# A change to a kernel

A Trainium2 kernel in raw Bass. Each change is traced through the code before it is run; then its result is given, and at the end why.

## The inputs

From the reference program:

~~~python
D_MODEL = 1024
BATCH = 1
SEQ = 256
DEPTH = 1
CHUNK = 64
CONV_WIDTH = 512
CONV_GROUPS = 8
CONV_TAPS = 3
N_HEADS = 8
HEAD_DIM = 64
ATTN_WIDTH = N_HEADS * HEAD_DIM
D_FF = 4 * D_MODEL
Q_BLOCK = 128
N_MOD = 6
EPS = 1e-6
IN_COLS = 3 * CONV_WIDTH + 3 * ATTN_WIDTH + 2 * D_MODEL
CONV_CH = 256
CONV_WIDTH_2 = 31
N_Q_HEADS = 12
N_KV_HEADS = 4
Q_PER_KV = N_Q_HEADS // N_KV_HEADS
NSA_WIDTH = N_Q_HEADS * HEAD_DIM
MIX_WIDTH = CONV_CH + NSA_WIDTH
KV_WIDTH = N_KV_HEADS * HEAD_DIM
CMP_LEN = 32
CMP_STRIDE = 16
CMP_HIDDEN = 256
SEL_BLOCK = 64
SEL_TOPK = 8
WINDOW = 512
Q_BLOCK_2 = 64
N_BRANCH = 3
FORCED_BONUS = 1000.0
D_FF_2 = -(-8 * D_MODEL // (3 * 256)) * 256
IN_COLS_2 = 2 * CONV_CH + NSA_WIDTH + 6 * KV_WIDTH + N_BRANCH * N_Q_HEADS
_drawn_inputs = setup_inputs
def setup_inputs(seed=0):
    out = dict(first_inputs(seed))
    for name, value in second_inputs(seed + 1).items():
        if name != "x":
            out[name + "_2"] = value
    return out
def setup_inputs(seed=0):
    import zlib
    import numpy as np
    out = dict(_drawn_inputs(seed))
    spreads = {}
    factors = {'b_ada': 3.136,
     'conv_b_2': 8.0,
     'conv_ln_g_2': 3.736,
     'conv_ln_b_2': 26.869,
     'cmp_k_pe_2': 48.864,
     'cmp_v_pe_2': 3.433}
    for name, (base, spread) in spreads.items():
        noise = np.random.default_rng([zlib.crc32(name.encode()), seed]).standard_normal(out[name].shape)
        drawn = base * np.exp(spread * noise) if base else spread * noise
        out[name] = jnp.asarray(drawn.astype(out[name].dtype))
    for name, factor in factors.items():
        out[name] = (out[name] * factor).astype(out[name].dtype)
    return out
~~~

## The kernel

This version passes the check below. Parts that the changes do not touch are left out, as marked.

~~~python
import math
import numpy as np
import concourse.bass as bass
from concourse import mybir
ALU = mybir.AluOpType
ACT = mybir.ActivationFunctionType
AX = mybir.AxisListType
F32 = mybir.dt.float32
F32R = mybir.dt.float32r
I32 = mybir.dt.int32
P = 128
CHUNK_COLS = 256
CHUNK_TILES = 8
N_RAW = 4
N_SPLIT = 3
# ... lines 16 to 28 left out
class Queues:
    def __init__(self, semaphores):
        self.sem = semaphores
# ... lines 32 to 34 left out
    def put(self, engine, issue, waits=(), signal=True):
        for sem, value in flat(waits):
# ... lines 37 to 43 left out
        sem = self.sem[engine]
        self.items[engine].append(lambda e: issue(e).then_inc(sem, 1))
        return (sem, self.count[engine])
    def load(self, engine, out, in_, sem, total, waits=()):
        self.put(engine, lambda e: e.dma_start(out, in_).then_inc(sem, 16), waits, signal=False)
        return (sem, total)
    def matmul(self, out, stationary, moving, start, stop, waits=(), signal=False):
        return self.put("pe", lambda e: e.matmul(out, stationary, moving, start=start, stop=stop,
                                                 skip_group_check=True), waits, signal)
    def transpose(self, out, in_, identity, waits=(), signal=False):
        return self.put("pe", lambda e: e.transpose(out, in_, identity), waits, signal)
    def act(self, out, in_, func, waits=(), scale=1.0, bias=None, accum=None):
        if bias is None:
            if accum is None:
                return self.put("act", lambda e: e.activation(out, in_, func, scale=scale), waits)
            return self.put("act", lambda e: e.activation(out, in_, func, scale=scale,
                                                          accum_out=accum), waits)
        if accum is None:
            return self.put("act", lambda e: e.activation(out, in_, func, scale=scale, bias=bias), waits)
        return self.put("act", lambda e: e.activation(out, in_, func, scale=scale, bias=bias,
                                                      accum_out=accum), waits)
    def tt(self, out, a, b, op, waits=(), engine="dve"):
        return self.put(engine, lambda e: e.tensor_tensor(out, a, b, op), waits)
    def ts(self, out, a, s1, op1, s2=None, op2=None, waits=(), engine="dve"):
        if op2 is None:
            return self.put(engine, lambda e: e.tensor_scalar(out, a, s1, None, op1), waits)
        return self.put(engine, lambda e: e.tensor_scalar(out, a, s1, s2, op1, op2), waits)
    def stt(self, out, a, s, b, op1, op2, waits=()):
        return self.put("dve", lambda e: e.scalar_tensor_tensor(out=out, in0=a, scalar=s, in1=b,
                                                                op0=op1, op1=op2), waits)
    def copy(self, out, in_, waits=(), engine="dve"):
        return self.put(engine, lambda e: e.tensor_copy(out, in_), waits)
    def recip(self, out, in_, waits=()):
        return self.put("dve", lambda e: e.reciprocal(out, in_), waits)
    def reduce(self, out, in_, op, waits=(), negate=False):
        return self.put("dve", lambda e: e.tensor_reduce(out, in_, AX.X, op, negate=negate), waits)
    def scan(self, out, a, b, initial, op1, op2, waits=()):
        return self.put("dve", lambda e: e.tensor_tensor_scan(out, a, b, initial, op1, op2), waits)
    def memset(self, out, value, waits=(), engine="dve"):
        return self.put(engine, lambda e: e.memset(out, value), waits)
def flat(waits):
    if waits is None:
# ... lines 86 to 91 left out
        self.hi, self.lo = hi, lo
        self.ready = [None] * tiles
class WeightStream:
    def __init__(self, q, raw, raw_sem, hi, lo):
        self.q, self.raw, self.raw_sem, self.hi, self.lo = q, raw, raw_sem, hi, lo
# ... lines 97 to 99 left out
        self.landed, self.raw_free, self.parts, self.split_free = [], [], [], []
    def add(self, source, split=True, use=None):
        rows, cols = source.shape
        assert rows % P == 0 and rows // P * cols <= CHUNK_TILES * CHUNK_COLS
        self.plan.append((source, use or split))
    def raw_view(self, n):
# ... lines 106 to 112 stand in the diff
                waits = self.raw_free[n - N_RAW] if n >= N_RAW else None
                source = self.plan[n][0].rearrange("(k p) c -> p k c", p=P)
                self.landed.append(self.q.load("sp", self.raw_view(n), source, self.raw_sem[n % N_RAW],
                                               16 * (n // N_RAW + 1), waits))
                self.raw_free.append(None)
# ... lines 118 to 123 stand in the diff
                    self.raw_free[n] = split(self.raw_view(n), self.landed[n])
                    if self.raw_free[n] is None:
                        return
                    self.parts.append(None)
                elif split:
                    slot = self.n_split % N_SPLIT
                    free = self.split_free[self.n_split - N_SPLIT] if self.n_split >= N_SPLIT else None
                    if self.n_split >= N_SPLIT and free is None:
                        return
                    kt, cols = source.shape[0] // P, source.shape[1]
                    hi = self.hi[slot][:, 0:kt * cols]
                    lo = self.lo[slot][:, 0:kt * cols]
                    raw = self.raw[n % N_RAW][:, 0:kt * cols]
                    t_hi = self.q.act(hi, raw, ACT.Copy, [self.landed[n], free])
                    t_lo = self.q.tt(lo, raw, hi.bitcast(F32), ALU.subtract, [t_hi, self.landed[n], free])
                    self.raw_free[n] = t_lo
                    shape = "p (k c) -> p k c"
                    self.parts.append((hi.rearrange(shape, k=kt), lo.rearrange(shape, k=kt),
                                       t_hi, t_lo, self.n_split))
                    self.n_split += 1
                    self.split_free.append(None)
                else:
                    self.parts.append(None)
                self.split += 1
                continue
            return
    def products(self, n):
        return sum(not callable(use) for _, use in self.plan[self.used:n])
    def next(self):
        self.ahead()
        while callable(self.plan[self.used][1]):
            self.used += 1
        self.used += 1
        return self.used - 1
    def done(self, n, ticket):
        if self.parts[n] is None:
            self.raw_free[n] = ticket
        else:
            self.split_free[self.parts[n][4]] = ticket
def build(nc, a, out):
    T, D = a["x"].shape[1], a["x"].shape[2]
    TT = T // P
    DT = D // P
# ... lines 167 to 169 left out
    HD = 64
# ... lines 171 to 173 left out
    CH2 = a["conv_b_2"].shape[1]
    TAPS2 = a["conv_w_2"].shape[1]
    KV = 4
    KVW = KV * HD
    QH = (a["w_out_2"].shape[1] - CH2) // HD
    PER_KV = QH // KV
    FF2 = a["w_down_2"].shape[1]
    CMP_LEN, CMP_HID = a["cmp_k_w1_2"].shape[1], a["cmp_k_w1_2"].shape[3]
    STRIDE = CMP_LEN // 2
    N_CHUNKS = T // STRIDE
    N_CMP = N_CHUNKS - 1
    assert T // 64 <= 8 and T <= 512
    INV_SQRT = HD ** -0.5
# ... lines 187 to 189 left out
    with fixed:
        def sem(name):
            return fixed.enter_context(nc.semaphore(name))
        def alloc(stack, name, shape, dt=F32):
            return stack.enter_context(nc.sbuf_tensor(name, shape, dt))
        q = Queues({name: sem("done_" + name) for name in ("sp", "pe", "act", "dve", "pool")})
        bank = [fixed.enter_context(nc.psum_tensor(f"bank{i}", [P, 512], F32)) for i in range(8)]
        bank_readers = [None] * 8
        SUMS = 3
# ... lines 199 to 201 left out
        stream = WeightStream(q, raw, [sem(f"raw_landed{i}") for i in range(N_RAW)], w_hi, w_lo)
        x_T = alloc(fixed, "x_T", [P, DT, T])
        act_hi = alloc(fixed, "act_hi", [P, DT, T], F32R)
        act_lo = alloc(fixed, "act_lo", [P, DT, T], F32R)
        wide = [alloc(fixed, f"wide{i}", [P, DT, T]) for i in range(3)]
        rms = alloc(fixed, "rms", [P, T])
        rstd = alloc(fixed, "rstd", [P, T])
        ident = alloc(fixed, "ident", [P, P])
# ... lines 210 to 212 left out
        rows = {0: [], 1: []}
# ... lines 214 to 229 left out
        row_tile = [alloc(fixed, f"row_tile{i}", [P, P]) for i in range(2)]
        col_tile = [alloc(fixed, f"col_tile{i}", [P, P]) for i in range(2)]
        def cols(name, first, n):
            part, at = row_at[name]
            return col_tile[part][:, at + first:at + first + n]
        mod_acc = [alloc(fixed, f"mod_acc{i}", [P, D]) for i in range(2)]
        mod = alloc(fixed, "mod", [P, 6 * DT])
        scale1 = alloc(fixed, "scale1", [P, DT])
        scale2 = alloc(fixed, "scale2", [P, DT])
        gain1 = alloc(fixed, "gain1", [P, DT])
        gain2 = alloc(fixed, "gain2", [P, DT])
# ... lines 241 to 253 left out
        at = 0
# ... lines 255 to 259 left out
        ADA_TILES = CHUNK_TILES * CHUNK_COLS // D
        ADA_CHUNKS = DT // ADA_TILES
# ... lines 262 to 282 left out
        SHIFT1, SCALE1, GATE1, SHIFT2, SCALE2, GATE2 = range(6)
# ... lines 284 to 308 left out
        at = 0
# ... lines 310 to 313 left out
        in2_order = ("cu", "cv", "q0", "ks", "g", "kw", "vs", "vw", "q1", "kc", "w1k0", "w1k1", "q2",
                     "vc", "w1v0", "w1v1")
        FIRST_HEAD_AFTER = in2_order.index("kw")
# ... lines 317 to 328 left out
        for s in columns("w_out_2", 0, D):
            stream.add(s)
        for c in range(0, FF2, CHUNK_COLS):
            for base in (0, FF2):
                for s in columns("w_gate_up_2", base + c, CHUNK_COLS):
# ... lines 334 to 348 stand in the diff
        ident_ready = q.put("pool", lambda e: e.affine_select(
            out=ident[:], in_=ident[:], compare_op=ALU.not_equal, fill=1.0, base=0,
            pattern=[[-1, P]], channel_multiplier=1), t)
        ones_ready = q.memset(ones[:], 1.0)
# ... lines 353 to 363 left out
                out=m, in_=m, compare_op=ALU.is_gt, fill=0.0, base=0,
                pattern=[[1, P]], channel_multiplier=-1), t)
        main_ring = [0, 1, 2]
        ring_pos = [0]
# ... lines 368 to 395 stand in the diff
                t = q.matmul(bank[b][:, k:k + 1], acc[:, k * P:(k + 1) * P], ones[:, 0:1], True, True,
                             [mod_chunk[v], ones_ready, bank_readers[b]], signal=(k == DT - 1))
            mod_acc_readers[v % 2], mod_acc_busy[v % 2] = t, False
            bank_readers[b] = q.tt(mod[:, v * DT:(v + 1) * DT], bank[b][:, 0:DT], cols("b_ada", v * DT, DT),
                                   ALU.add, [t, cols_ready])
            mod_vector[v] = bank_readers[b]
            return bank_readers[b]
# ... lines 403 to 409 left out
        def split_tiles(act, k, n, source, ready, free=None):
            t_hi = q.act(act.hi[:, k:k + n, :], source, ACT.Copy, [ready, free])
            t_lo = q.tt(act.lo[:, k:k + n, :], source, act.hi[:, k:k + n, :].bitcast(F32),
                        ALU.subtract, [t_hi, ready, free])
            for i in range(k, k + n):
                act.ready[i] = [t_hi, t_lo]
            return [t_hi, t_lo]
        squares = wide[2]
        pending_sums = []
        sums_done = [None]
# ... lines 420 to 435 stand in the diff
                      scale=1.0 / width, bias=eps[:, 0:1])
            bank_readers[SUMS] = t
            return q.recip(rstd[:], rms[:], [t, free])
        def preload(func):
# ... lines 440 to 464 stand in the diff
                for tt_ in range(TT):
# ... lines 466 to 481 stand in the diff
            v_nat = alloc(phase, "v_nat", [P, TT, ATTN])
            c_gate = alloc(phase, "c_gate", [P, CT, T])
            b_gate = alloc(phase, "b_gate", [P, CT, T])
            padded = alloc(phase, "padded", [P, CT, T + 2])
# ... lines 486 to 502 left out
            def stick_scores(h):
# ... lines 504 to 507 left out
                free = head.get(h - 2)
                t1 = q.act(beta[h % 2][:], bank[b][:, 0:3 * P], ACT.Sigmoid, [t, free], scale=INV_SQRT)
                t2 = q.act(nbeta[h % 2][:], bank[b][:, 0:3 * P], ACT.Sigmoid, [t, free], scale=-INV_SQRT)
# ... lines 511 to 592 left out
            for i in range(DT // 2):
                b = next_bank()
                t = product(b, mixed)
                s2 = slice(2 * i, 2 * i + 2)
# ... lines 597 to 600 left out
            for i in range(DT // 2):
                b = next_bank()
                t = product(b, heads_o)
                s2 = slice(2 * i, 2 * i + 2)
# ... lines 605 to 608 left out
                merged_ready = split_tiles(act, 2 * i, 2, gates[1][:, s2, :], t, act_free[0])
                between()
            t = q.ts(scale2[:], mod[:, SCALE2 * DT:(SCALE2 + 1) * DT], 1.0, ALU.add, waits=mod_vector[SCALE2])
            t2 = q.tt(scale2[:], scale2[:], cols("g_pre_mlp", 0, DT), ALU.mult, t)
# ... lines 613 to 647 stand in the diff
            hidden = Split(alloc(phase, "hidden_hi", [P, FT, T], F32R), alloc(phase, "hidden_lo", [P, FT, T], F32R), FT)
# ... lines 649 to 656 stand in the diff
                t = q.tt(r, r, r, ALU.mult, t)
                relu_free[i % 4] = split_tiles(hidden, 2 * i, 2, r, t)
# ... lines 659 to 674 stand in the diff
            q2 = alloc(phase, "q2", [HD, QH, T])
            keys = {n: alloc(phase, n + "_T", [HD, KV, T]) for n in ("ks", "kw")}
            vals = {n: alloc(phase, n + "_nat", [P, TT, KVW]) for n in ("vs", "vw")}
            gate = alloc(phase, "gate", [P, TT, 3 * QH])
            bias = alloc(phase, "bias", [P, QH, 3 * P])
# ... lines 680 to 691 left out
            C_ROWS = C_HEADS * N_CMP
# ... lines 693 to 697 left out
            free = mlp_done
            conv_u = wide[0][:, 0:CT2, :]
            conv_s = wide[0][:, CT2:2 * CT2, :]
# ... lines 701 to 707 left out
            N_WINDOWS = (KV + 1) * N_CHUNKS - 1
# ... lines 709 to 725 left out
            dist_c_ready = q.ts(dist_c[:], dist_ci[:], -0.5 * (CMP_LEN - 1), ALU.add, waits=[t, free])
# ... lines 727 to 741 left out
            cmp_zeros = q.memset(cmp_in[:, :, KV, :], 0.0, free, engine="pool")
            pad2_ready = q.memset(conv_pad[:, :, 0:PAD], 0.0, act.ready[DT - 1], engine="pool")
            ready = {}
            conv_done = [None] * CT2
# ... lines 746 to 752 stand in the diff
                    if eng == "dve":
                        t = q.stt(conv_acc[:, j, :], conv_pad[:, j, k:k + T], tap, conv_acc[:, j, :],
                                  ALU.mult, ALU.add, t)
                    else:
                        tmp = conv_tmp[:, k % 2, :]
                        tm = q.ts(tmp, conv_pad[:, j, k:k + T], tap, ALU.mult, waits=t if k > 2 else None, engine=eng)
# ... lines 759 to 767 left out
            def pair_tokens(name):
                waits = [ready[name], cmp_zeros, ready.get("cmp_in_free")]
                out_ = []
                for g in range(KV):
                    src = cmp_raw[g % 2 * HD:(g % 2 + 1) * HD, g // 2, :].rearrange(
                        "p (c l two) -> p two l c", two=2, l=STRIDE // 2)
                    for par in range(2):
                        o = cmp_in[par * HD:(par + 1) * HD, :, g, :]
                        if par:
                            out_.append(q.act(o, src[:, par], ACT.Copy, waits))
                        else:
# ... lines 779 to 785 stand in the diff
                src = stream.raw_view(c)
                dst = bank[SUMS][0:N_WINDOWS, 0:CMP_HID]
                for j in range(CHUNK_TILES):
                    first = half == 0 and j == 0
                    flat_in = cmp_in[:, j].rearrange("p g c -> p (g c)")
                    t = q.matmul(dst, flat_in[:, half:half + N_WINDOWS], src[:, j, :], first,
                                 half == 1 and j == CHUNK_TILES - 1,
                                 [stream.landed[c], ready["cmp_in"], bank_readers[SUMS] if first else None],
                                 signal=(j == CHUNK_TILES - 1))
# ... lines 795 to 799 left out
            def cmp_hidden():
# ... lines 801 to 805 left out
                src = bank[b][:, 0:2 * P].rearrange("p (m g c) -> p m g c", m=2, c=N_CHUNKS)
# ... lines 807 to 818 left out
            def cmp_values():
# ... lines 820 to 829 left out
                for h in range(QH):
                    g, i = h // PER_KV, h % C_HEADS
                    t2 = q.ts(vc_own[:, h, :], bank[b][0:C_ROWS, g * HD:(g + 1) * HD], own_rows[:, i:i + 1],
                              ALU.mult, waits=[t, own_ready])
                ready["vc"] = bank_readers[b] = t2
            def cmp_scores():
# ... lines 836 to 851 left out
                t = q.ts(stat_c[:], stat_c[:], MASK_LIMIT, ALU.max, waits=t)
# ... lines 853 to 855 left out
                t = q.ts(stat_c[:], stat_c[:], 1e-30, ALU.max, waits=t)
# ... lines 857 to 871 left out
            def conv_norm_begin():
# ... lines 873 to 875 left out
                t = bank_readers[SUMS] = q.ts(mean, bank[SUMS][:, 0:T], 1.0 / CH2, ALU.mult,
                                              waits=[t, ready["vc_nat_free"]])
                for j in range(CT2):
                    t2 = q.tt(conv_acc[:, j, :], conv_acc[:, j, :], mean, ALU.subtract, [t, conv_done[j]])
# ... lines 880 to 886 stand in the diff
                    t = q.tt(z, z, rstd[:], ALU.mult, [rstd_ready, ready["centred"]])
                    t = q.ts(z, z, cols("conv_ln_g_2", j, 1), ALU.mult, cols("conv_ln_b_2", j, 1), ALU.add, waits=t)
                    t = q.act(z, z, ACT.Silu, t)
                    split_tiles(act, j, 1, conv_acc[:, j:j + 1, :], t, act_free[0])
# ... lines 891 to 901 left out
            def softmax(h):
                g, par = h // PER_KV, h % N_HEADS_IN_FLIGHT
                ts_ = []
                for br, (kn, _) in enumerate(BR):
# ... lines 906 to 911 left out
                    for i, (lo_, hi_) in enumerate(((0, P), (P, 3 * P))):
                        c = 2 * br + i
                        t2 = q.reduce(neg_max[par][:, c:c + 1], sc[:, lo_:hi_], ALU.max,
# ... lines 915 to 918 left out
            def normalise(h):
                par = h % N_HEADS_IN_FLIGHT
                tot = total[par]
                t = q.ts(tot[:], tot[:], 1e-30, ALU.max, waits=exps[h])
# ... lines 923 to 926 left out
                for br in range(2):
                    for i, (lo_, hi_) in enumerate(((0, P), (P, 3 * P))):
                        c = 2 * br + i
                        sc = score[2 * par + br]
                        out_.append(q.ts(sc[:, lo_:hi_], sc[:, lo_:hi_], tot[:, c:c + 1], ALU.mult, waits=t,
# ... lines 932 to 946 left out
            def attend(h, probs_T_ready):
                g, par, base = h // PER_KV, h % 2, h % 2 * HD
                o = bank[O2_BANK][base:base + HD, :]
                for br, (_, vn) in enumerate(BR):
# ... lines 951 to 953 left out
                    t = q.matmul(o[:, P:T], v[:, 1, g * HD:(g + 1) * HD], p_T[:, 2 * P:3 * P], False, br == 1,
                                 signal=True)
# ... lines 956 to 960 left out
            def head_step(h):
                if 2 <= h <= QH + 1:
                    probs_T[h - 2] = turn(h - 2, probs[h - 2])
                if h < QH:
                    softmax(h)
                if 1 <= h <= QH:
# ... lines 967 to 1007 stand in the diff
            def background(engine, n):
                while n and work[engine]:
                    try:
                        next(work[engine][0])
                        n -= 1
# ... lines 1013 to 1024 stand in the diff
            for h in range(QH + 3):
                head_step(h)
                background("dve", 3)
# ... lines 1028 to 1033 left out
            for i in range(QH // 2):
                b = next_bank()
                for h in (2 * i, 2 * i + 1):
                    base = h % 2 * HD
                    t = q.matmul(bank[b][base:base + HD, 0:T], vc_own[:, h, :], pc_T[:, h // C_HEADS, :], True, True,
                                 [ready["vc"], ready["pc_T"], bank_readers[b]], signal=True)
                t = bank_readers[b] = q.tt(heads_o2[i], heads_o2[i], bank[b][:, 0:T], ALU.add, [t, ready["o", i]])
# ... lines 1041 to 1046 stand in the diff
            s2 = slice(2 * i, 2 * i + 2)
# ... lines 1048 to 1079 stand in the diff
        out_v = out_nat[:].rearrange("p k t -> p (k t)").rearrange("p (t d) -> p t d", t=TT)
        fin = []
        for k in range(DT):
            fin.append(q.stt(normed[:, k, :], x_T[:, k, :], cols("final_norm", k, 1), rstd[:], ALU.mult, ALU.mult,
                             [rstd_ready, x_ready[k]]))
        n_stores = 0
        for tt_ in range(TT):
            for k in range(0, DT, 4):
# ... lines 1088 to 1097 left out
                q.load("sp", out[0, tt_ * P:(tt_ + 1) * P, k * P:(k + 4) * P], out_v[:, tt_, k * P:(k + 4) * P],
                       out_sem, 16 * n_stores, t)
        q.put("sp", lambda e: e.wait_ge(out_sem, 16 * n_stores), signal=False)
# ... lines 1101 to 1103 left out
        def _(e):
# ... lines 1105 to 1141 left out
~~~

## The check

Each version is built for the chip and then run in the instruction-level simulator with its race detector on. The run must end, and the outputs must be finite and agree with the reference within bounds. A version can fail by a data race, a semaphore race, a deadlock, NaN or inf, wrong values, a read of memory that it has not written, or a refusal by the build. The simulator fills memory that was never written with NaN and refuses most reads of bytes that still belong to an earlier tile.

## Change 1, to the kernel above

~~~diff
--- before.py
+++ after.py
@@ -106,7 +106,7 @@
         source, _ = self.plan[n]
         kt, cols = source.shape[0] // P, source.shape[1]
         return self.raw[n % N_RAW][:, 0:kt * cols].rearrange("p (k c) -> p k c", k=kt)
-    def ahead(self):
+    def ahead(self, limit=None):
         while True:
             n = self.loaded
             if n < len(self.plan) and (n < N_RAW or self.raw_free[n - N_RAW] is not None):
@@ -118,6 +118,8 @@
                 self.loaded += 1
                 continue
             n = self.split
+            if limit is not None and n >= limit:
+                return
             if n < self.loaded and self.products(n) < N_SPLIT:
                 source, split = self.plan[n]
                 if callable(split):
@@ -334,15 +336,18 @@
                     stream.add(s)
         for s in columns("w_down_2", 0, D):
             stream.add(s)
-        rows_sem, x_sem, w2_sem, out_sem = sem("rows_landed"), sem("x_landed"), sem("w2_landed"), sem("stored")
+        rows_sem = [sem("rows0_landed"), sem("rows1_landed")]
+        x_sem, w2_sem, out_sem = sem("x_landed"), sem("w2_landed"), sem("stored")
         x_nat = wide[0]
         x_nat_v = x_nat[:].rearrange("p k t -> p (k t)").rearrange("p (t d) -> p t d", t=TT)
-        n_rows = sum(len(r) for r in rows.values())
+        def load_rows(part):
+            n = len(rows[part])
+            for at, source in rows[part]:
+                ticket = q.load("act", row_tile[part][at:at + source.shape[0], :], source, rows_sem[part], 16 * n)
+            return ticket
+        rows_landed = [load_rows(0)]
         x_landed = q.load("act", x_nat_v, a["x"][0].rearrange("(t p) d -> p t d", p=P), x_sem, 16)
-        for part in (0, 1):
-            for at, source in rows[part]:
-                rows_landed = q.load("act", row_tile[part][at:at + source.shape[0], :], source,
-                                     rows_sem, 16 * n_rows)
+        rows_landed.append(load_rows(1))
         for dst, name in ((w2k, "cmp_k_w2_2"), (w2v, "cmp_v_w2_2")):
             w2_landed = q.load("act", dst[:], w(name).rearrange("(m p) d -> p m d", p=P), w2_sem, 32)
         t = q.memset(ident[:], 0.0, engine="pool")
@@ -368,28 +373,40 @@
         def next_bank():
             ring_pos[0] += 1
             return main_ring[ring_pos[0] % len(main_ring)]
+        def passes(n, b, act, k, start, stop, tokens_first=False, k0=0):
+            hi, lo, t_hi, t_lo, _ = stream.parts[n]
+            kt, n_cols = hi.shape[1], hi.shape[2]
+            first, ticket = start and k == 0, None
+            last_m = (TT if tokens_first else n_cols // P) - 1
+            for m in range(last_m + 1):
+                for wp, ap, t_w in ((hi, act.hi, t_hi), (hi, act.lo, t_hi), (lo, act.hi, t_lo)):
+                    if tokens_first:
+                        dst = bank[b][:, m * n_cols:(m + 1) * n_cols]
+                        lhs, rhs = ap[:, k0 + k, m * P:(m + 1) * P], wp[:, k, :]
+                    else:
+                        dst = bank[b][:, m * T:(m + 1) * T]
+                        lhs, rhs = wp[:, k, m * P:(m + 1) * P], ap[:, k0 + k, :]
+                    ticket = q.matmul(dst, lhs, rhs, first, stop and k == kt - 1 and wp is lo,
+                                      [t_w, act.ready[k0 + k], bank_readers[b] if first else None],
+                                      signal=(k == kt - 1 and m == last_m and wp is lo))
+                    first = False
+            return ticket
         def product(b, act, k0=0, start=True, stop=True, tokens_first=False):
             n = stream.next()
-            hi, lo, t_hi, t_lo, _ = stream.parts[n]
-            kt, n_cols = hi.shape[1], hi.shape[2]
-            first = start
-            for k in range(kt):
-                last_m = (TT if tokens_first else n_cols // P) - 1
-                for m in range(last_m + 1):
-                    for wp, ap, t_w in ((hi, act.hi, t_hi), (hi, act.lo, t_hi), (lo, act.hi, t_lo)):
-                        if tokens_first:
-                            dst = bank[b][:, m * n_cols:(m + 1) * n_cols]
-                            lhs, rhs = ap[:, k0 + k, m * P:(m + 1) * P], wp[:, k, :]
-                        else:
-                            dst = bank[b][:, m * T:(m + 1) * T]
-                            lhs, rhs = wp[:, k, m * P:(m + 1) * P], ap[:, k0 + k, :]
-                        ticket = q.matmul(dst, lhs, rhs, first, stop and k == kt - 1 and wp is lo,
-                                          [t_w, act.ready[k0 + k], bank_readers[b] if first else None],
-                                          signal=(k == kt - 1 and m == last_m and wp is lo))
-                        first = False
+            for k in range(stream.parts[n][0].shape[1]):
+                ticket = passes(n, b, act, k, start, stop, tokens_first, k0)
             stream.done(n, ticket)
             flush_sums()
             return ticket
+        def two_products(b0, b1, act):
+            n0, n1 = stream.next(), stream.next()
+            for k in range(DT):
+                t0 = passes(n0, b0, act, k, True, True)
+                t1 = passes(n1, b1, act, k, True, True)
+            stream.done(n0, t0)
+            stream.done(n1, t1)
+            flush_sums()
+            return [t0, t1]
         def modulation_sum(v):
             b, acc = next_bank(), mod_acc[v % 2]
             for k in range(DT):
@@ -420,16 +437,17 @@
         def flush_sums():
             while pending_sums:
                 pending_sums.pop(0)()
-        def norm_begin(k, n, source, ready, free=None, last=DT - 1, pair_add=True):
-            t = q.act(squares[:, k:k + n, :], source, ACT.Square, [ready, free])
-            if n == 2 and pair_add:
-                t = q.tt(squares[:, k, :], squares[:, k, :], squares[:, k + 1, :], ALU.add, t)
-            def sum_(t=t):
+        def norm_begin(k, n, source, ready, free=None, last=DT - 1, pair_add=None):
+            t_squares = t = q.act(squares[:, k:k + n, :], source, ACT.Square, [ready, free])
+            if pair_add:
+                t = q.tt(squares[:, k, :], squares[:, k, :], squares[:, k + 1, :], ALU.add, t, engine=pair_add)
+            def sum_():
                 for i in range(k, k + (1 if pair_add else n)):
-                    final = i == last or (n == 2 and pair_add and k + 1 == last)
+                    final = i == last or (pair_add is not None and k + 1 == last)
                     sums_done[0] = q.matmul(bank[SUMS][:, 0:T], ones[:], squares[:, i, :], i == 0, final,
                                             [t, ones_ready, bank_readers[SUMS] if i == 0 else None], signal=True)
             pending_sums.append(sum_)
+            return t_squares
         def norm_end(width, free=None):
             flush_sums()
             t = q.act(rms[:], bank[SUMS][:, 0:T], ACT.Sqrt, [sums_done[0], eps_ready, free],
@@ -440,25 +458,34 @@
             return q.act(scratch1[:], eps[:], func, eps_ready)
         act = Split(act_hi, act_lo, DT)
         act_free = [None]
-        def modulated(scale, shift, rstd_ready, x_ready, more):
-            y = wide[1]
-            for k in range(0, DT, 2):
-                ts_ = []
-                for i in (k, k + 1):
-                    t = q.stt(y[:, i, :], x_T[:, i, :], scale[:, i:i + 1], rstd[:], ALU.mult, ALU.mult,
-                              [rstd_ready, x_ready[i], more])
-                    if shift is not None:
-                        t = q.act(y[:, i, :], y[:, i, :], ACT.Identity, [t, more], bias=shift[:, i:i + 1])
-                    ts_.append(t)
-                split_tiles(act, k, 2, y[:, k:k + 2, :], ts_, act_free[0])
-        for part in (0, 1):
+        y = wide[1]
+        scaled = [None] * DT
+        def scale_tile(k, scale, waits):
+            scaled[k] = q.stt(y[:, k, :], x_T[:, k, :], scale[:, k:k + 1], rstd[:], ALU.mult, ALU.mult, waits)
+        def shift_tile_high(k, shift, shift_ready):
+            act.ready[k] = [q.act(act.hi[:, k, :], y[:, k, :], ACT.Identity, [scaled[k], shift_ready, act_free[0]],
+                                  bias=shift[:, k:k + 1])]
+        def shift_tile_low(k, shift, shift_ready):
+            act.ready[k].append(q.stt(act.lo[:, k, :], y[:, k, :], shift[:, k:k + 1], act.hi[:, k, :].bitcast(F32),
+                                      ALU.add, ALU.subtract, [act.ready[k], scaled[k], shift_ready, act_free[0]]))
+        def scaled_parts(k, n, gain, ready):
+            for i in range(k, k + n):
+                t_hi = q.act(act.hi[:, i, :], x_T[:, i, :], ACT.Copy, [ready, cols_ready, act_free[0]],
+                             scale=gain[:, i:i + 1])
+                act.ready[i] = [t_hi, q.stt(act.lo[:, i, :], x_T[:, i, :], gain[:, i:i + 1],
+                                            act.hi[:, i, :].bitcast(F32), ALU.mult, ALU.subtract,
+                                            [t_hi, ready, cols_ready, act_free[0]])]
+        rstd_2 = rstd[:].rearrange("p (o t) -> p o t", o=1).to_broadcast([P, 2, T])
+        def transpose_rows(part):
+            b = next_bank()
             n = sum(s.shape[0] for _, s in rows[part])
-            t = q.transpose(bank[part][:, 0:n], row_tile[part][0:n, :], ident[0:n, 0:n],
-                            [rows_landed, ident_ready], signal=True)
-            cols_ready = q.copy(col_tile[part][:, 0:n], bank[part][:, 0:n], t)
-            bank_readers[part] = cols_ready
+            t = q.transpose(bank[b][:, 0:n], row_tile[part][0:n, :], ident[0:n, 0:n],
+                            [rows_landed[part], ident_ready, bank_readers[b]], signal=True)
+            bank_readers[b] = q.copy(col_tile[part][:, 0:n], bank[b][:, 0:n], t)
+            return bank_readers[b]
+        cols_ready = transpose_rows(0)
+        stream.ahead(2)
         x_ready = [None] * DT
-        sums = None
         for k in range(0, DT, 2):
             b = next_bank()
             for j in range(2):
@@ -466,16 +493,23 @@
                     t = q.transpose(bank[b][:, j * T + tt_ * P:j * T + (tt_ + 1) * P],
                                     x_nat_v[:, tt_, (k + j) * P:(k + j + 1) * P], ident[:],
                                     [x_landed, ident_ready, bank_readers[b]], signal=(j + tt_ == 2))
-            t = q.copy(x_T[:, k:k + 2, :], bank[b][:].rearrange("p (k t) -> p k t", k=2), t)
-            bank_readers[b] = t
-            x_ready[k] = x_ready[k + 1] = t
-            norm_begin(k, 2, x_T[:, k:k + 2, :], t)
+            src = bank[b][:].rearrange("p (k t) -> p k t", k=2)
+            t2 = x_ready[k] = x_ready[k + 1] = q.act(x_T[:, k:k + 2, :], src, ACT.Copy, t)
+            bank_readers[b] = [t2, norm_begin(k, 2, src, t)]
+        cols1_ready = transpose_rows(1)
         rstd_ready = norm_end(D)
-        stream.ahead()
-        mod_ready = [modulation_sum(v) for v in (SCALE1, SHIFT1)]
-        t = q.ts(scale1[:], mod[:, DT:2 * DT], 1.0, ALU.add, waits=mod_ready)
+        stream.ahead(ADA_CHUNKS + 1)
+        t = modulation_sum(SCALE1)
+        t = q.ts(scale1[:], mod[:, DT:2 * DT], 1.0, ALU.add, waits=t)
         t = q.tt(scale1[:], scale1[:], cols("g_pre_mix", 0, DT), ALU.mult, t)
-        modulated(scale1, mod[:, 0:DT], rstd_ready, x_ready, t)
+        stream.ahead(2 * ADA_CHUNKS)
+        for k in range(DT):
+            scale_tile(k, scale1, [rstd_ready, x_ready[k], t])
+        stream.ahead(2 * ADA_CHUNKS + 1)
+        t_shift = modulation_sum(SHIFT1)
+        for k in range(DT):
+            shift_tile_high(k, mod[:, 0:DT], t_shift)
+            shift_tile_low(k, mod[:, 0:DT], t_shift)
         preload(ACT.Sigmoid)
         with mixer1 as phase:
             qk_T = [alloc(phase, f"{n}_T", [P, HEADS // 2, T]) for n in "qk"]
@@ -613,35 +647,46 @@
             t1 = q.tt(gain1[:], mod[:, GATE1 * DT:(GATE1 + 1) * DT], cols("g_post_mix", 0, DT), ALU.mult,
                       mod_vector[GATE1])
             mod_ready = [t1, t2, mod_vector[SHIFT2]]
-        def residual_norm(source, gain, rstd_ready):
+        def residual_norm(source, gain, rstd_ready, then=None):
             ready = []
             for k in range(DT):
                 t = q.stt(source[:, k, :], source[:, k, :], gain[:, k:k + 1], rstd[:], ALU.mult, ALU.mult,
                           [rstd_ready, mod_ready])
-                t = q.tt(x_T[:, k, :], x_T[:, k, :], source[:, k, :], ALU.add, t,
-                         engine="pool" if k in (1, 3, 5) else "dve")
+                t = q.tt(x_T[:, k, :], x_T[:, k, :], source[:, k, :], ALU.add, t)
                 ready.append(t)
                 if k % 2:
-                    norm_begin(k - 1, 2, x_T[:, k - 1:k + 1, :], ready[-2:], rstd_ready, pair_add=False)
-            return ready, ready
+                    if then:
+                        then(k - 1, ready[-2:])
+                    norm_begin(k - 1, 2, x_T[:, k - 1:k + 1, :], ready[-2:], rstd_ready,
+                               pair_add="pool" if k < DT - 1 else None)
+            return ready
+        def branch_tiles(branch, i, b, t, free=None):
+            src = bank[b][:].rearrange("p (k t) -> p k t", k=2)
+            t_squares = norm_begin(2 * i, 2, src, t, free, pair_add="dve" if i < DT // 2 - 1 else None)
+            bank_readers[b] = [q.copy(branch[:, 2 * i:2 * i + 2, :], src, [t, free]), t_squares]
+            return bank_readers[b]
         branch = wide[0]
         for i in range(DT // 2):
             b = next_bank()
             t = act_free[0] = product(b, act)
-            s2 = slice(2 * i, 2 * i + 2)
-            t = bank_readers[b] = q.copy(branch[:, s2, :], bank[b][:].rearrange("p (k t) -> p k t", k=2), t)
-            norm_begin(2 * i, 2, branch[:, s2, :], t, merged_ready)
+            branch_tiles(branch, i, b, t, merged_ready)
             between()
         rstd_ready = norm_end(D)
-        x_ready, t = residual_norm(branch, gain1, rstd_ready)
-        rstd_ready = norm_end(D, t)
-        modulated(scale2, mod[:, 3 * DT:4 * DT], rstd_ready, x_ready, mod_ready)
+        x_ready = residual_norm(branch, gain1, rstd_ready)
+        rstd_ready = norm_end(D, x_ready)
+        shift2 = mod[:, SHIFT2 * DT:(SHIFT2 + 1) * DT]
+        for k in range(DT + 2):
+            if k < DT:
+                scale_tile(k, scale2, [rstd_ready, x_ready[k], mod_ready])
+                shift_tile_high(k, shift2, mod_ready)
+            if k >= 2:
+                shift_tile_low(k - 2, shift2, mod_ready)
         def accumulate_tiles(source, n_tiles, evacuate):
             for i in range(DT // 2):
                 b = next_bank()
                 for r in range(0, n_tiles, CHUNK_TILES):
                     t = product(b, source, k0=r, start=(r == 0), stop=(r + CHUNK_TILES >= n_tiles))
-                bank_readers[b] = evacuate(i, bank[b][:].rearrange("p (k t) -> p k t", k=2), t)
+                evacuate(i, b, t)
             return t
         with ExitStack() as phase:
             FT = FF // P
@@ -649,8 +694,15 @@
             relu = [wide[0][:, 2 * i:2 * i + 2, :] for i in range(4)]
             relu_free = [x_ready[DT - 1]] * 4
             for i in range(FT // 2):
-                b = next_bank()
-                t = act_free[0] = product(b, act)
+                if i == 0:
+                    b_next, b = next_bank(), next_bank()
+                    t_next, t = act_free[0] = two_products(b_next, b, act)
+                    b, b_next, t, t_next = b_next, b, t_next, t
+                elif i == 1:
+                    b, t = b_next, t_next
+                else:
+                    b = next_bank()
+                    t = act_free[0] = product(b, act)
                 r = relu[i % 4]
                 t = bank_readers[b] = q.act(r, bank[b][:].rearrange("p (k t) -> p k t", k=2), ACT.Relu,
                                             [t, relu_free[i % 4]])
@@ -659,16 +711,13 @@
                 between()
             mod_ready = q.tt(gain2[:], mod[:, GATE2 * DT:], cols("g_post_mlp", 0, DT), ALU.mult, mod_vector[GATE2])
             branch = wide[1]
-            def evacuate(i, src, t):
-                t = q.copy(branch[:, 2 * i:2 * i + 2, :], src, [t, act_free[0]])
-                norm_begin(2 * i, 2, branch[:, 2 * i:2 * i + 2, :], t)
-                return t
+            def evacuate(i, b, t):
+                branch_tiles(branch, i, b, t, act_free[0])
             mlp_done = accumulate_tiles(hidden, FT, evacuate)
         rstd_ready = norm_end(D)
-        x_ready, t = residual_norm(branch, gain2, rstd_ready)
-        rstd_ready = norm_end(D, t)
-        modulated(cols("attn_norm_2", 0, DT), None, rstd_ready, x_ready, cols_ready)
-        preload(ACT.Sigmoid)
+        def attn_parts(k, ready):
+            scaled_parts(k, 2, cols("attn_norm_2", 0, DT), ready)
+        x_ready = residual_norm(branch, gain2, rstd_ready, then=attn_parts)
         with ExitStack() as phase:
             CT2 = CH2 // P
             PAD = TAPS2 - 1
@@ -746,7 +795,7 @@
             def mixer_conv(j):
                 eng = "pool" if j == 0 else "dve"
                 t = q.ts(conv_acc[:, j, :], conv_pad[:, j, 0:T], cols("conv_w_2", j, 1), ALU.mult,
-                         cols("conv_b_2", j, 1), ALU.add, waits=[ready["pad"], pad2_ready, cols_ready], engine=eng)
+                         cols("conv_b_2", j, 1), ALU.add, waits=[ready["pad"], pad2_ready, cols1_ready], engine=eng)
                 for k in range(1, TAPS2):
                     yield
                     tap = cols("conv_w_2", k * CT2 + j, 1)
@@ -779,7 +828,7 @@
                             out_.append(q.copy(o, src[:, par], waits))
                 ready["cmp_raw_free"] = list(out_)
                 out_.append(q.copy(cmp_in[:, :, KV, 0:2], cols(f"cmp_{name[0]}_pe_2", 0, CMP_LEN // 2).rearrange(
-                    "p (s l) -> p l s", s=2), [cols_ready, waits]))
+                    "p (s l) -> p l s", s=2), [cols1_ready, waits]))
                 ready["cmp_in"] = out_
             def compress(half):
                 c = stream.next()
@@ -880,7 +929,7 @@
                     norm_begin(j, 1, conv_acc[:, j:j + 1, :], t2, ready["cmp_raw_free"], last=CT2 - 1)
                 ready["centred"] = t2
             def conv_norm_end():
-                rstd_ready = norm_end(CH2)
+                rstd_ready = norm_end(CH2, ready["rstd_free"])
                 preload(ACT.Silu)
                 for j in range(CT2):
                     z = conv_acc[:, j, :]
@@ -967,41 +1016,51 @@
                     probs[h - 1] = normalise(h - 1)
                 if 3 <= h:
                     attend(h - 3, probs_T[h - 3])
-            def chunk(name):
+            def chunk(name, b=None, t=None):
                 if name.startswith("w1"):
                     compress(int(name[3]))
                     return
-                b = next_bank()
-                t = product(b, act, tokens_first=(name in ("vs", "vw", "g")))
-                act_free[0] = t
+                if b is None:
+                    b = next_bank()
+                    t = act_free[0] = product(b, act, tokens_first=(name in ("vs", "vw", "g")))
                 src = bank[b][:].rearrange("p (k t) -> p k t", k=2)
+                t = [t, rstd_ready]
                 if name == "cu":
-                    t = ready["cu"] = q.copy(conv_u, src, [t, x_ready, rstd_ready])
+                    t = ready["cu"] = q.tt(conv_u, src, rstd_2, ALU.mult, [t, x_ready])
                 elif name == "cv":
-                    t = q.act(conv_s, src, ACT.Sigmoid, t)
+                    t = q.tt(conv_s, src, rstd_2, ALU.mult, [t, x_ready])
                     bank_readers[b] = t
-                    ready["pad"] = q.tt(conv_pad[:, :, PAD:], conv_u, conv_s, ALU.mult,
-                                        [t, ready["cu"], act.ready[DT - 1]])
+                    t = q.act(conv_s, conv_s, ACT.Sigmoid, t)
+                    ready["pad"] = q.tt(conv_pad[:, :, PAD:], conv_u, conv_s, ALU.mult, [t, ready["cu"]])
                     work["dve"].append(mixer_conv(1))
                     work["pool"].append(mixer_conv(0))
+                    return
                 elif name in ("kc", "vc"):
-                    t = ready[name] = q.act(cmp_raw, src, ACT.Copy, [t, rstd_ready, ready.get("cmp_raw_free")])
+                    t = ready[name] = ready["rstd_free"] = q.tt(cmp_raw, src, rstd_2, ALU.mult,
+                                                                [t, ready.get("cmp_raw_free")])
                     pair_tokens(name)
                 elif name[0] == "q":
                     for j in range(4):
                         s_ = bank[b][j % 2 * HD:(j % 2 + 1) * HD, j // 2 * T:(j // 2 + 1) * T]
-                        t2 = q.act(q2[:, 4 * int(name[1]) + j, :], s_, ACT.Copy, [t, free])
+                        t2 = q.tt(q2[:, 4 * int(name[1]) + j, :], s_, rstd[j % 2 * HD:(j % 2 + 1) * HD, :],
+                                  ALU.mult, [t, free])
                     t = ready[name] = t2
                 elif name in ("ks", "kw"):
                     for g in range(KV):
                         s_ = bank[b][g % 2 * HD:(g % 2 + 1) * HD, g // 2 * T:(g // 2 + 1) * T]
-                        t2 = q.copy(keys[name][:, g, :], s_, [t, free])
+                        t2 = q.tt(keys[name][:, g, :], s_, rstd[g % 2 * HD:(g % 2 + 1) * HD, :], ALU.mult, [t, free])
                     t = ready[name] = t2
                 elif name in ("vs", "vw"):
-                    t = ready[name] = q.copy(vals[name][:], src, [t, free])
+                    for tt_ in range(TT):
+                        t2 = q.ts(vals[name][:, tt_, :], src[:, tt_, :], rstd_col[:, tt_:tt_ + 1], ALU.mult,
+                                  waits=[t, rstd_col_ready, free])
+                    t = ready[name] = t2
                 else:
-                    t = ready["g"] = q.act(gate[:], bank[b][:, 0:TT * 3 * QH].rearrange(
-                        "p (t c) -> p t c", t=TT), ACT.Sigmoid, [t, free])
+                    for tt_ in range(TT):
+                        t2 = q.ts(gate[:, tt_, :], bank[b][:, tt_ * 3 * QH:(tt_ + 1) * 3 * QH],
+                                  rstd_col[:, tt_:tt_ + 1], ALU.mult, waits=[t, rstd_col_ready, free])
+                    t = t2
+                    ready["g"] = q.act(gate[:], gate[:], ACT.Sigmoid, t)
                     preload(ACT.Exp)
                 bank_readers[b] = t
             work = {"dve": [bias_tables()], "pool": []}
@@ -1013,12 +1072,27 @@
                     except StopIteration:
                         work[engine].pop(0)
             main_ring[:] = [0, 1]
+            rstd_col = alloc(phase, "rstd_col", [P, TT])
             chunks = list(in2_order[FIRST_HEAD_AFTER + 1:])
             stages = {chunks.index("w1k1") + 1: cmp_hidden, chunks.index("w1k1") + 2: cmp_keys,
                       chunks.index("w1k1") + 3: cmp_scores, chunks.index("w1k1") + 4: cmp_turn,
                       chunks.index("w1v1") + 1: cmp_hidden, chunks.index("w1v1") + 2: cmp_values,
                       QH: conv_norm_begin, QH + 1: conv_norm_end}
-            for name in in2_order[:FIRST_HEAD_AFTER + 1]:
+            b0, b1 = next_bank(), next_bank()
+            t0, t1 = act_free[0] = two_products(b0, b1, act)
+            rstd_ready = norm_end(D, x_ready)
+            background("dve", 2)
+            preload(ACT.Sigmoid)
+            chunk("cu", b0, t0)
+            chunk("cv", b1, t1)
+            b = next_bank()
+            for tt_ in range(TT):
+                t = q.transpose(bank[b][:, tt_ * P:(tt_ + 1) * P], rstd[:, tt_ * P:(tt_ + 1) * P], ident[:],
+                                [rstd_ready, bank_readers[b]], signal=(tt_ == TT - 1))
+            rstd_col_ready = bank_readers[b] = q.copy(
+                rstd_col[:], bank[b][:, 0:TT * P].rearrange("p (k t) -> p k t", k=TT)[:, :, 0], [t, free])
+            assert in2_order[0:2] == ("cu", "cv")
+            for name in in2_order[2:FIRST_HEAD_AFTER + 1]:
                 background("dve", 6)
                 background("pool", 2)
                 chunk(name)
@@ -1041,6 +1115,7 @@
                 split_tiles(act, CT2 + i, 1, heads_o2[i].rearrange("p (k t) -> p k t", k=1), t, act_free[0])
             preload(ACT.Sqrt)
             mixer2_done = list(act.ready)
+        ffn_tiles = []
         for i in range(DT // 2):
             b = next_bank()
             t = act_free[0] = product(b, act)
@@ -1048,32 +1123,39 @@
             t = bank_readers[b] = q.tt(x_T[:, s2, :], x_T[:, s2, :], bank[b][:].rearrange("p (k t) -> p k t", k=2),
                                        ALU.add, t)
             x_ready[2 * i] = x_ready[2 * i + 1] = t
-            norm_begin(2 * i, 2, x_T[:, s2, :], t)
-        rstd_ready = norm_end(D)
-        modulated(cols("ffn_norm_2", 0, DT), None, rstd_ready, x_ready, cols_ready)
-        preload(ACT.Silu)
+            ffn_tiles.append((2 * i, t))
+            norm_begin(2 * i, 2, x_T[:, s2, :], t, pair_add="dve")
+        for k, t in ffn_tiles:
+            scaled_parts(k, 2, cols("ffn_norm_2", 0, DT), t)
         with ExitStack() as phase:
             FT = FF2 // P
             hidden = Split(alloc(phase, "hidden2_hi", [P, FT, T], F32R), alloc(phase, "hidden2_lo", [P, FT, T], F32R), FT)
             silu = [wide[0][:, 2 * i:2 * i + 2, :] for i in range(4)]
             silu_free = [mixer2_done] * 4
             for i in range(FT // 2):
-                b = next_bank()
-                t = product(b, act)
+                b, b_up = next_bank(), next_bank()
+                if i == 0:
+                    t, t_up = act_free[0] = two_products(b, b_up, act)
+                    rstd_ready = norm_end(D)
+                    preload(ACT.Silu)
+                else:
+                    t = product(b, act)
                 s_ = silu[i % 4]
-                t_silu = bank_readers[b] = q.act(s_, bank[b][:].rearrange("p (k t) -> p k t", k=2), ACT.Silu,
-                                                 [t, silu_free[i % 4]])
-                b = next_bank()
-                t = act_free[0] = product(b, act)
-                t = bank_readers[b] = q.tt(s_, bank[b][:].rearrange("p (k t) -> p k t", k=2), s_, ALU.mult,
-                                           [t, t_silu])
+                t = bank_readers[b] = q.tt(s_, bank[b][:].rearrange("p (k t) -> p k t", k=2), rstd_2, ALU.mult,
+                                           [t, rstd_ready, silu_free[i % 4]])
+                t = q.act(s_, s_, ACT.Silu, t)
+                t = q.tt(s_, s_, rstd_2, ALU.mult, [t, rstd_ready], engine="pool")
+                if i:
+                    t_up = act_free[0] = product(b_up, act)
+                t = bank_readers[b_up] = q.tt(s_, bank[b_up][:].rearrange("p (k t) -> p k t", k=2), s_, ALU.mult,
+                                              [t, t_up])
                 silu_free[i % 4] = split_tiles(hidden, 2 * i, 2, s_, t)
             preload(ACT.Sqrt)
-            def evacuate2(i, src, t):
-                t = q.tt(x_T[:, 2 * i:2 * i + 2, :], x_T[:, 2 * i:2 * i + 2, :], src, ALU.add, t)
+            def evacuate2(i, b, t):
+                x_tiles = x_T[:, 2 * i:2 * i + 2, :]
+                t = bank_readers[b] = q.tt(x_tiles, x_tiles, bank[b][:].rearrange("p (k t) -> p k t", k=2), ALU.add, t)
                 x_ready[2 * i] = x_ready[2 * i + 1] = t
-                norm_begin(2 * i, 2, x_T[:, 2 * i:2 * i + 2, :], t)
-                return t
+                norm_begin(2 * i, 2, x_tiles, t, pair_add="dve" if i < DT // 2 - 1 else None)
             accumulate_tiles(hidden, FT, evacuate2)
         rstd_ready = norm_end(D)
         normed, out_nat = wide[1], wide[0]
~~~

### Trace

1. The diff in order:
 - `ahead(limit)`: caps how many chunks are split.
 - `rows_sem` becomes two semaphores, and `load_rows(0)` goes before the x load.
 - `passes`, `product` and `two_products`: matmuls into one or two banks.
 - `norm_begin`: `pair_add` is now an engine name, and the Square ticket is returned.
 - `modulated` is replaced by `scale_tile`, `shift_tile_high`, `shift_tile_low` and `scaled_parts`. `rstd_2` and `transpose_rows` are added.
 - x transposes: copy and Square both on ACT, from PSUM.
 - `branch_tiles`: Square (ACT) and copy (DVE) read one bank.
 - MLP 1: the first two products are paired.
 - Mixer 2: `rstd` is applied after the products, and `rstd_col` is new. `conv_norm_end` gains `ready["rstd_free"]`.
 - FFN 2: gate and up are paired, and `rstd` is applied on DVE and Pool.

2. Semaphores. `load_rows(part)` gives each load of a part the total `16 * n` on its own semaphore. Only the full total of that part can meet the wait. No load of part 1 can fill part 0's count.

3. `cols_ready` now covers only part 0. Could a reader of part 1 run early? Its copy is a DVE instruction placed before `norm_end(D)`, so its DVE count is below that of `rstd_ready`. Everything that descends from `rstd_ready` is behind it. The conv and `cmp_*_pe_2` readers name `cols1_ready`. The row assignment is left out. A SCALE1 sum behind chunks 2 to 4 of `mod_acc` would sit behind later DVE counts in any case.

4. Stream limits. `ADA_TILES` = 2048/1024 = 2 and `ADA_CHUNKS` = 4. `ahead(2)` splits chunks 0 and 1, `ahead(5)` splits 2 to 4, then 8 and 9. SCALE1 needs its four chunks first. The plan order is in left-out lines, and the old tuple `(SCALE1, SHIFT1)` does not contradict it.

5. `two_products` calls `next()` twice before any `done`. Is the second part present? With `N_SPLIT` = 3, the first `next()` splits while `products(n) < 3`: n0, n1 and n2, whose older slots are done. The second call wants n0's slot, finds `free is None` and returns. `parts[n1]` already exists. For MLP 1 an ada callable could sit between them. SHIFT2 and SCALE2 were summed before this, so only GATE2 remains, and the interleaving is left out.

6. `passes` flags. For k=0, `first = start and k == 0` starts the bank once. The m=1 columns then find cleared bits and overwrite. The Trainium skill's PSUM page states this for groups on disjoint columns with one `first_mm`. At k=7 the last matmul (m=1, `wp is lo`) signals. The two products use different banks, so alternating them clears nothing of the other.

7. MLP 1 swap: n0 is in the first bank with t0. After the tuple assignment, `b, t` are the first and `b_next, t_next` the second. `between()` at i=0 may take the third ring bank, leaving `b_next` alone. At i=1 a further sum would take the first bank, whose `bank_readers` is the ReLU. It closes.

8. Start of the kernel. `transpose_rows(0)` takes bank 1, the x pairs take 2, 0, 1, 2, and part 1 takes bank 0. Each waits on `bank_readers`. The x bank readers are `[t2, norm_begin(...)]`, both ACT, so both reads free the bank. The sums have no pair add: eight matmuls, `final` at i=7.

9. Shift tiles. `act.hi = y + shift`. `act.lo = (y + shift) - hi`, waiting on `act.ready[k]`, `scaled[k]` and `act_free[0]`. `put` walks the waits before `append` extends the list, so there is no wait on itself. In the second use k runs to DT+1=9 and `shift_tile_low` covers 0 to 7.

10. `branch_tiles`. The Square waits `[t, free]`, and so does the copy, on another engine and the same bank. Do they overlap? For i=0..2 `pair_add="dve"` puts an add on DVE waiting for the Square ahead of the copy, so the FIFO orders the copy after the Square. For i=3 `pair_add` is None and nothing orders the two reads. The Trainium skill's PSUM page says an ACT read beside a DVE read of one bank and quadrant raises `PSUM_COLLISION` on silicon. As a memory race it is read against read: no byte changes. Whether the simulator's detector counts reads against reads is not shown. This stays open as a risk.

11. `squares` reuse. Residual squares wait `rstd_ready`, which follows the last sum of the branch. The Pool add works on SBUF only, and the PE sum waits on its ticket. The last pair has no add, and both tiles are summed with `final` at i=7.

12. Mixer 2. `attn_parts` writes `act.hi` and `act.lo` from `x_T` after `ready[-2:]` and `act_free[0]`. PE order is products 0 and 1, then the flushed sums. The Sqrt waits on those sums. Splits needed by the products were queued on ACT and DVE before the Sqrt, so there is no cycle. `norm_end(D, x_ready)` protects `rstd` against the residual readers.

13. Does delayed `rstd` meet buffers reused early? `conv_u` waits `x_ready` and `rstd_ready`. `cmp_raw`, whose freeing ticket also guards `squares`, keeps `rstd_ready` through `t = [t, rstd_ready]`. The removed `act.ready[DT-1]` on `pad` is implied by product t. `pad2_ready` waits `act.ready[DT-1]`, whose low half follows the last DVE residual add.

14. Banks 0 and 1 hold cu and cv. The `rstd` transpose takes the next ring bank, the one of cu, and waits on the `conv_u` multiply. All rows of `rstd` are equal because of the `ones` matmul, so column 0 of the transpose is `rstd` per token. `rstd_col` is written after `free` = `mlp_done`. q and key slices pair PSUM and SBUF inputs on the same start partition (0 or 64), one of them from PSUM. These are legal for DVE.

15. `rstd` is overwritten in `conv_norm_end` after `rstd_free`. vc is the last projection that reads `rstd` in `in2_order`, and earlier readers are lower DVE counts. The PE transpose is behind `rstd_col_ready`.

16. FFN 2. Plan order gate, up matches `two_products(b, b_up)`. The value is silu(g·r)·r·u, which equals silu(rg)·(ru). Pool touches only SBUF. The final multiply waits `[t, t_up]`, and `bank_readers[b]` is the first DVE read. `scaled_parts` runs after the last output product set `act_free[0]`. Rewrites of `x_T` in `evacuate2` follow hidden tiles that depend on both the products and `rstd_ready`. Final sums: pairs 0 to 2 added, the last pair separately, `final` at 7.

17. Weighing: semaphores, slot accounting, scaling algebra and buffer reuse all close. The riskiest new access is the unordered ACT and DVE read of one bank at i=3 in `branch_tiles`. Its later overwrite is ordered by `bank_readers[b] = [copy, t_squares]`, and both accesses only read. The forecast is a pass, with a bank conflict as the main alternative.

Verdict before the run: it passes the check (chance of passing: 66 in 100).

### Result

The version failed with a data race.

~~~text
PsumBankConflict: PSUM bank conflict (core 0): Activation READ(bank1) and the earlier DVE READ(bank1) both use PSUM bank 1, partitions 0-31, and nothing orders them: the earlier instruction is DVE instruction #187 and engine Activation is only synchronized with DVE instructions through #181.
Prior Instruction I-7779 : DVE TensorCopy wait:S[done_pe]>=77 out=[dt.float32@wide0_set+1536:[[2048, 128], [1, 512]]] in=[dt.float32@bank1_set:[[512, 128], [1, 512]]]  update:S[done_dve]++1
Current Instruction I-6712 : ACT Activation wait:S[done_pe]>=77 out=[dt.float32@wide2_set+1536:[[2048, 128], [1, 512]]] in=[dt.float32@bank1_set:[[512, 128], [1, 512]], 0, 1, 0] func=ActivationFunctionType.Square  update:S[done_act]++1
~~~

## Trying a fix

Step 10 found it and left it open. `wide0_set+1536` is `branch` tiles 6 and 7, so `i` is 3. The TensorCopy (I-7779, DVE #187) and the Square (I-6712) wait only for `done_pe` 77, and Activation knows DVE only through #181. The copy needs the Square's ticket.

~~~diff
--- before.py
+++ after.py
@@ -664,5 +664,5 @@
             src = bank[b][:].rearrange("p (k t) -> p k t", k=2)
             t_squares = norm_begin(2 * i, 2, src, t, free, pair_add="dve" if i < DT // 2 - 1 else None)
-            bank_readers[b] = [q.copy(branch[:, 2 * i:2 * i + 2, :], src, [t, free]), t_squares]
+            bank_readers[b] = [q.copy(branch[:, 2 * i:2 * i + 2, :], src, [t, free, t_squares]), t_squares]
             return bank_readers[b]
         branch = wide[0]
~~~

The copy now starts after the Square has finished with the bank, in both uses of `branch_tiles`, at `i` 3 as well. For the first three pairs the added wait repeats the order that the DVE pair add gave. The Square is queued before the copy and waits for nothing later, so no cycle arises, and no space is added. What remains is the untested second mixer and second FFN, where a hidden fault may show. Chance of passing: 79 in 100.

The patched version passed the check.

The run confirms the cause: with the copy waiting for `t_squares`, the conflict is gone and nothing later fails in the simulator; the patched version was not run on a chip. The patch cures the fault in both uses of `branch_tiles`. It keeps the copy on DVE and gives up only the overlap of the two reads at `i` 3, which was the fault itself. No other printed place needs the same mending. The try named only the second mixer and the second FFN as untested; the first run had not reached MLP 1 either, since its products wait on the Square that was stopped.

## Why change 1 failed

The deciding rule comes from the message and the Trainium skill's PSUM page: two engines on one bank and quadrant need an order, reads against reads included. The page measured ScalarE-read with VectorE-read raising `PSUM_COLLISION`, mostly with wrong data.

Before the change the copy alone read the bank; the Square read `branch[:, s2, :]` in SBUF and waited for the copy. A chip would be harmed whenever the two reads overlap, which their shared wait allows.

The trace in hindsight. Step 10 found the exact pair and the missing order at i = 3, then said "As a memory race it is read against read: no byte changes" and left the detector's rule open. Step 17 turned that into a pass: "both accesses only read". The check as printed does not say whether a bank conflict counts as a data race, so that point was rightly open before the run. But the PSUM page cited in step 10 itself includes reads against reads and reports wrong data: the bytes of the bank may stay as they are, yet what the copy and the Square write can be wrong.

Step 17 rightly says that `bank_readers[b] = [copy, t_squares]` orders the later overwrite; that list does not order the two readers against each other.

Step 10 also did not say that `evacuate` in MLP 1 calls the same function and has the same hole at i = 3. The patched version covers it.

Step 4's "then 8 and 9" are limits, not chunks: `ahead(8)` can split chunks 5 to 7, `ahead(9)` chunk 8. This does not touch the verdict.

To carry over. When a change lets a second engine read or write a PSUM bank, require an order between the two engines' accesses wherever they share a bank and a 32-partition quadrant, reads against reads included, on every trip; an add that orders them only as a side effect may be absent where its option is None.
